# A change to a kernel

A Trainium2 kernel in raw Bass. Each change is traced through the code before it is run; then its result is given, and at the end why.

## The inputs

From the reference program:

~~~python
D_MODEL = 1024
BATCH = 1
SEQ = 256
DEPTH = 2
GRID_W = 64
CTX_LEN = 256
N_MIXERS = 3
MOD_CHUNKS = 6
NORM_EPS = 1e-6
SGU_CHUNK = 128
SGU_WIDTH = 2 * D_MODEL
SGU_GROUPS = 8
SGU_GROUP_DIM = SGU_WIDTH // SGU_GROUPS
POOL_WINDOWS = (2, 4, 8, 16)
POOL_WIDTH = D_MODEL
POOL_GROUPS = len(POOL_WINDOWS)
POOL_GROUP_DIM = POOL_WIDTH // POOL_GROUPS
HEAD_DIM = 128
N_Q_HEADS = D_MODEL // HEAD_DIM
N_KV_HEADS = 2
Q_PER_KV = N_Q_HEADS // N_KV_HEADS
AXIS_DIM = HEAD_DIM // 2
ROPE_THETA = 10000.0
ATTN_BLOCK = 128
PEER_HEADS = 8
PEER_KEYS = 128
PEER_EXPERTS = PEER_KEYS * PEER_KEYS
PEER_TOPK = 16
PEER_QDIM = 256
PEER_HALF = PEER_QDIM // 2
PEER_CHUNK = 128
kernel_name = 'hybrid_diffusion_sgu_pool_gqa_peer'
_drawn_inputs = setup_inputs
def setup_inputs(seed: int = 0) -> dict:
    key = jax.random.key(seed)
    ks = iter(jax.random.split(key, 32))
    def nrm(shape, scale):
        return jax.random.normal(next(ks), shape, jnp.float32) * scale
    d = D_MODEL
    n_sgu = len(range(0, DEPTH, N_MIXERS))
    n_pool = len(range(1, DEPTH, N_MIXERS))
    n_attn = len(range(2, DEPTH, N_MIXERS))
    qkv_w = (N_Q_HEADS + 2 * N_KV_HEADS) * HEAD_DIM
    return {
        'x': nrm((BATCH, SEQ, d), 1.0),
        'c': nrm((BATCH, d), 1.0),
        'ctx': nrm((BATCH, CTX_LEN, d), 1.0),
        'c_ctx': nrm((d,), 1.0),
        'ada_w': nrm((DEPTH, d, MOD_CHUNKS * d), 0.5 * d ** -0.5),
        'ada_b': nrm((DEPTH, MOD_CHUNKS * d), 0.02),
        'norm1_g': 1.0 + nrm((DEPTH, d), 0.05),
        'norm2_g': 1.0 + nrm((DEPTH, d), 0.05),
        'sgu_w_in': nrm((n_sgu, d, 2 * SGU_WIDTH), d ** -0.5),
        'sgu_v_gain': 1.0 + nrm((n_sgu, SGU_WIDTH), 0.05),
        'sgu_w_s': nrm((n_sgu, SGU_GROUPS, SGU_CHUNK, SGU_CHUNK), SGU_CHUNK ** -0.5),
        'sgu_b_s': 1.0 + nrm((n_sgu, SGU_GROUPS, SGU_CHUNK), 0.05),
        'sgu_w_out': nrm((n_sgu, SGU_WIDTH, d), SGU_WIDTH ** -0.5),
        'pool_w_in': nrm((n_pool, d, POOL_WIDTH), d ** -0.5),
        'pool_w_grp': nrm((n_pool, POOL_GROUPS, POOL_GROUP_DIM, POOL_GROUP_DIM), POOL_GROUP_DIM ** -0.5),
        'pool_scale': 1.0 + nrm((n_pool, POOL_WIDTH), 0.05),
        'pool_w_out': nrm((n_pool, POOL_WIDTH, d), POOL_WIDTH ** -0.5),
        'attn_w_qkv': nrm((n_attn, d, qkv_w), d ** -0.5),
        'attn_q_gain': 1.0 + nrm((n_attn, HEAD_DIM), 0.05),
        'attn_k_gain': 1.0 + nrm((n_attn, HEAD_DIM), 0.05),
        'attn_w_o': nrm((n_attn, N_Q_HEADS * HEAD_DIM, d), (N_Q_HEADS * HEAD_DIM) ** -0.5),
        'peer_w_q': nrm((DEPTH, d, PEER_HEADS * PEER_QDIM), d ** -0.5),
        'peer_k1': nrm((DEPTH, PEER_HEADS, PEER_KEYS, PEER_HALF), PEER_HALF ** -0.5),
        'peer_k2': nrm((DEPTH, PEER_HEADS, PEER_KEYS, PEER_HALF), PEER_HALF ** -0.5),
        'peer_u': nrm((DEPTH, PEER_EXPERTS, d), d ** -0.5),
        'peer_v': nrm((DEPTH, PEER_EXPERTS, d), PEER_HEADS ** -0.5),
        'final_gain': 1.0 + nrm((d,), 0.05),
    }
def setup_inputs(seed=0):
    import zlib
    import numpy as np
    out = dict(_drawn_inputs(seed))
    spreads = {}
    factors = {'norm2_g': 2.966, 'sgu_v_gain': 4.01, 'sgu_b_s': 4.168, 'pool_scale': 4.04}
    for name, (base, spread) in spreads.items():
        noise = np.random.default_rng([zlib.crc32(name.encode()), seed]).standard_normal(out[name].shape)
        drawn = base * np.exp(spread * noise) if base else spread * noise
        out[name] = __import__('jax').numpy.asarray(drawn.astype(out[name].dtype))
    for name, factor in factors.items():
        out[name] = (out[name] * factor).astype(out[name].dtype)
    return out
~~~

## The kernel

This version passes the check below. Parts that the changes do not touch are left out, as marked.

~~~python
from contextlib import ExitStack
import concourse.bass as bass
import numpy as np
from concourse import mybir
P = 128
D = 1024
KT = D // P
T = 256
TT = T // P
LAYERS = 2
CHUNKS = 6
EPS = 1e-6
SGU_W = 2048
SGU_FT = SGU_W // P
SGU_G = 8
# ... lines 16 to 18 left out
HK = HEADS * TOPK
# ... lines 20 to 22 left out
RAW = 4
BANKS = 4
HALF = 512
# ... lines 26 to 32 left out
BASE = {}
TOTAL = 0
for _name, _layer, _tiles in STREAM:
    BASE[_name, _layer] = TOTAL
    TOTAL += _tiles
def build(nc, xt_d, c_d, ada_d, adab_d, n1_d, n2_d, fg_d, w_in_d, vg_d, ws_d, bs_d, w_out_d, p_in_d, p_grp_d,
# ... lines 39 to 42 left out
    ds = bass.ds
# ... lines 44 to 50 left out
    with ctx:
        def sb(name, shape, dt=fp32, at=None):
            return (at or ctx).enter_context(nc.sbuf_tensor(name, shape, dt))
        def sem(name):
            return ctx.enter_context(nc.semaphore(name))
        XT = sb("XT", [P, KT, T])
        with ExitStack() as one:
            raw = [sb(f"raw{s}", [P, KT * P], at=one) for s in range(RAW)]
        wL = [sb(f"wL{s}", [P, KT * P], f32r) for s in range(RAW)]
        wH = [sb(f"wH{s}", [P, KT * P], f32r) for s in range(RAW)]
# ... lines 61 to 64 left out
        hH, hL = hX[:, :, 0, :], hX[:, :, 1, :]
# ... lines 66 to 89 left out
        eps = sb("eps", [P, 1])
        mean_w = sb("mean_w", [P, P])
        ident = sb("ident", [P, P])
        iota = sb("iota", [P, KEYS])
        tick = sb("tick", [P, 8])
        ssq = sb("ssq", [P, 8])
        ssum = sb("ssum", [P, TT])
        vstd = sb("vstd", [P, TT])
# ... lines 98 to 102 left out
        with ExitStack() as mix:
            UV = sb("UV", [P, 32, T], at=mix)
            gH = sb("gH", [P, SGU_FT, T], f32r, at=mix)
            gL = sb("gL", [P, SGU_FT, T], f32r, at=mix)
            vtok = sb("vtok", [P, TT, SGU_W], at=mix)
            sq = sb("sq", [P, KT, T], at=mix)
            hf = sb("hf", [P, KT, T], at=mix)
            bs = sb("bs", [P, SGU_G, P], at=mix)
            ws = sb("ws", [P, SGU_G, P], at=mix)
# ... lines 112 to 118 left out
        with ExitStack() as ad:
# ... lines 120 to 123 left out
            acc_s = sb("acc_s", [P, 3, D], at=ad)
# ... lines 125 to 133 left out
            S = sb("S", [P, TT, 2 * HEADS, KEYS], at=tk)
# ... lines 135 to 150 left out
        ring = [ctx.enter_context(nc.psum_tensor(f"ring{b}", [P, 512], fp32)) for b in range(BANKS)]
        O = [ctx.enter_context(nc.psum_tensor(f"O{b}", [P, 512], fp32)) for b in range(4)]
# ... lines 153 to 155 left out
        s_small = sem("s_small")
# ... lines 157 to 163 left out
        s_acc = sem("s_acc")
        s_modp = sem("s_modp")
        s_mod = sem("s_mod")
        s_raw = [sem(f"s_raw{x}") for x in range(RAW)]
        s_h = sem("s_h")
        s_l0 = sem("s_l0")
        s_l1 = sem("s_l1")
        s_low = sem("s_low")
        s_low_p = sem("s_low_p")
        s_pe = sem("s_pe")
        s_bank_a = sem("s_bank_a")
        s_bank_v = sem("s_bank_v")
        s_res = sem("s_res")
        s_sq = sem("s_sq")
        s_ms = sem("s_ms")
        s_std = sem("s_std")
# ... lines 180 to 191 stand in the diff
        s_vn = sem("s_vn")
        s_mixed = sem("s_mixed")
        s_sv = sem("s_sv")
        s_gf = sem("s_gf")
        s_gH = sem("s_gH")
        s_gL = sem("s_gL")
# ... lines 198 to 215 left out
        s_vstep = sem("s_vstep")
        s_out = sem("s_out")
        block = ctx.enter_context(nc.Block())
        def pool_bank(n):
            return (O[0], O[1], O[2], O[3], ring[2], ring[3], O[0], O[1])[n]
        def score_bank(b, tt):
            return O[2 * (b % 2) + tt]
# ... lines 223 to 228 stand in the diff
        FIRST, SMALL = 16 * len(first_loads), 16 * len(small_loads)
        NORMS = 2 * LAYERS + 1
        ADA_FRONT, ADA_U0, ADA_V0, ADA_U1 = 2 * KT, 5 * KT, 6 * KT, 11 * KT
        ADA_U = (ADA_U0, ADA_U1)
        ADA_END = 12 * KT
        ADA_SLOTS = tuple(s for s in range(12) if s % 3 < 2)
# ... lines 235 to 237 left out
        W_V, W_U, W_OUT = BASE["w_v", 0], BASE["w_u", 0], BASE["w_out", 0]
# ... lines 239 to 242 left out
        HALVES = (0, BASE["p_in", 1] - BASE["u", 0])
# ... lines 244 to 246 left out
        def _(sp):
            def load(src, base, i, s, first=False):
                if not first:
                    sp.wait_ge(s_pe, 4 * i + (base + s - 3))
                tile = src[s] if first else src[ds(4 * i + s, 1)]
                sp.dma_start(raw[s % RAW][:, :], tile).then_inc(s_raw[s % RAW], 16)
            def load_ada(place, m):
                sp.wait_ge(s_acc, m - len(place) + 1)
                sp.dma_start(place[m % len(place)][:, :], ada_d[m]).then_inc(s_ada[m % 4], 16)
            def load_ada_v(x, k):
                sp.wait_ge(s_acc, KT * x + (ADA_V0 + k - 3))
                sp.dma_start(ada_v[k % 4][:, :], ada_d[ds(KT * x + (ADA_V0 + k), 1)]).then_inc(s_ada[k % 4], 16)
            for dst, src in first_loads:
                sp.dma_start(dst, src).then_inc(s_first, 16)
            for m in range(ADA_FRONT):
                sp.dma_start(ada_f[m][:, :], ada_d[(m + KT) % ADA_FRONT]).then_inc(s_front[m], 16)
# ... lines 263 to 316 left out
            for p in range(4):
                sp.wait_ge(s_hf, p + 1)
                sp.dma_start(out_d[:, 2 * p:2 * p + 2, :], hf[:, 2 * p:2 * p + 2, :]).then_inc(s_out, 16)
            sp.wait_ge(s_out, 64)
        @block.gpsimd
        def _(pool):
            pool.memset(ident[:, :], 0.0).then_inc(s_const, 1)
            pool.memset(mean_w[:, :], 1.0 / D).then_inc(s_const, 1)
            pool.memset(eps[:, :], EPS).then_inc(s_const, 1)
# ... lines 326 to 328 left out
            pool.wait_ge(s_const, 5)
            pool.affine_select(out=ident[:, :], in_=ident[:, :], compare_op=ALU.not_equal, fill=1.0, base=0,
                               pattern=[[-1, P]], channel_multiplier=1).then_inc(s_const, 1)
            def low_second(base, i, s, n=1):
                pool.wait_ge(s_h, 4 * i + (base + s + 1))
                nc.gpsimd.tensor_tensor(wL[s % RAW][:, HALF:], raw[s % RAW][:, HALF:], wH[s % RAW][:, HALF:].bitcast(fp32),
# ... lines 335 to 342 stand in the diff
                nc.gpsimd.tensor_tensor(wL[s % RAW][:, :], raw[s % RAW][:, :], wH[s % RAW][:, :].bitcast(fp32),
                                        ALU.subtract).then_inc(s_low_p, 1)
            for layer in range(LAYERS):
                base, end = (0, BASE["p_in", 1])[layer], BASE["u", layer]
                if layer == 0:
                    front_low(0)
# ... lines 349 to 358 left out
                if layer == 0:
                    pool.wait_ge(s_h, BASE["p_in", 1] + 3)
                    pool.wait_ge(s_acc, ADA_U1)
                    pool.dma_start(UV[:, 0:8, :], p_grp_d).then_inc(s_late, 16)
                    pool.wait_ge(s_pe, BASE["v", 0] + 116)
# ... lines 364 to 366 left out
        def _(act):
            def split_high(base, i, s):
                act.wait_ge(s_raw[s % RAW], 16 * i + (base + s) // 4 * 16 + 16)
                nc.scalar.activation(wH[s % RAW][:, :], raw[s % RAW][:, :], ACT.Copy).then_inc(s_h, 1)
            def ahead(base, i, s):
                split_high(base, i, s + 3)
            def square(j):
                return nc.scalar.activation(sq[:, j, :], XT[:, j, :], ACT.Square).then_inc(s_sq, 1)
            def root(n):
                act.wait_ge(s_ms, n + 1)
                for tt in range(TT):
                    nc.scalar.activation(std[:, tt:tt + 1], O[tt][:, 0:1], ACT.Sqrt, bias=eps[:, :]).then_inc(s_std, 1)
# ... lines 379 to 386 stand in the diff
                if n < NORMS - 1:
                    for k in range(KT):
# ... lines 389 to 394 stand in the diff
            def warm():
                nc.scalar.activation(tick[:, 6:7], eps[:, :], ACT.Gelu)
            def warm_root():
                nc.scalar.activation(tick[:, 6:7], eps[:, :], ACT.Sqrt)
            act.wait_ge(s_first, FIRST)
            nc.scalar.activation(csT[:, :], csT[:, :], ACT.Silu).then_inc(s_silu, 1)
            act.wait_ge(s_const, 6)
            warm_root()
            act.wait_ge(s_x, 16)
            for j in range(KT):
                square(j)
            act.wait_ge(s_const, 6)
            norm(0)
# ... lines 408 to 440 stand in the diff
                            if 0 < 2 * j + kk < 15:
                                ahead(W_OUT, j // 2, 2 * (j % 2) + kk)
                            if j == 0 and kk:
                                warm_root()
                        if j:
                            act.wait_ge(s_bank_v, 4 + j)
# ... lines 447 to 449 left out
                else:
# ... lines 451 to 456 left out
                    for j in range(KT):
                        ahead(base, j // 4, j % 4)
                        act.wait_ge(s_pe, base + j + 1)
# ... lines 460 to 558 left out
                for tt in range(TT):
                    nc.scalar.activation(otok[:, tt, 0:512], O[2 * tt][:, :], ACT.Copy).then_inc(s_oc_a, 1)
                act.wait_ge(s_pe, base + EXP_TILES)
                nc.scalar.activation(otok[:, 1, 512:1024], O[3][:, :], ACT.Copy).then_inc(s_oc_a, 1)
# ... lines 563 to 567 left out
        def _(dve):
            steps = [0]
            def step(ins):
                steps[0] += 1
                ins.then_inc(s_vstep, 1)
                return steps[0]
            def after(n):
                dve.wait_ge(s_vstep, n)
            def low_first(base, i, s, n=1):
                width = D if base < W_OUT and base + 4 * i + s < W_OUT else HALF
# ... lines 578 to 587 stand in the diff
                                        ALU.subtract).then_inc(s_low, 1)
            def ahead(base, i, s):
                low_first(base, i, s + 2)
            def ahead_whole(base, i, s):
                low_tile(base, i, s + 2)
            def add_ada(sums, x, tile, m, k):
                a, w = sums[:, x, :], csT[:, k:k + 1]
                if k == 0:
                    nc.vector.tensor_scalar(a, tile[:, :], w, None, ALU.mult).then_inc(s_acc, 1)
                else:
                    dve.wait_ge(s_acc, m)
                    nc.vector.scalar_tensor_tensor(a, tile[:, :], w, a, ALU.mult, ALU.add).then_inc(s_acc, 1)
# ... lines 600 to 602 left out
            def ada_tile(place, sums, x, m):
                dve.wait_ge(s_ada[m % 4], 16 * ((m - ADA_FRONT) // 4 + 1))
                add_ada(sums, x, place[m % len(place)], m, m % KT)
            def ada_tile_v(x, k):
                dve.wait_ge(s_ada[k % 4], 32 * x + 16 * ((ADA_V0 - ADA_FRONT + k) // 4 + 1))
                a, t, w = acc_v[:, ds(x, 1), :].rearrange("p a d -> p (a d)"), ada_v[k % 4][:, :], csT[:, k:k + 1]
                if k == 0:
                    nc.vector.tensor_scalar(a, t, w, None, ALU.mult).then_inc(s_acc, 1)
                else:
                    dve.wait_ge(s_acc, KT * x + (ADA_V0 + k))
                    nc.vector.scalar_tensor_tensor(a, t, w, a, ALU.mult, ALU.add).then_inc(s_acc, 1)
            def modulations(n, chunks, bank, norms, unit=None):
                lo, hi = chunks[0] * KT, (chunks[-1] + 1) * KT
                dve.wait_ge(s_modp, n)
                last = step(nc.vector.tensor_tensor(mod[:, lo:hi], bank[:, 0:hi - lo], adab[:, lo:hi], ALU.add))
                after(last)
                if unit is not None:
                    last = step(nc.vector.tensor_scalar(mod[:, lo:hi], mod[:, lo:hi], unit, None, ALU.mult))
                for m in norms:
                    gain = (n1, n2)[m % 2]
                    last = step(nc.vector.scalar_tensor_tensor(gs[:, m, :], modcol(m // 2, 3 * (m % 2) + 1), 1.0,
                                                               gain[:, m // 2 * KT:m // 2 * KT + KT], ALU.add, ALU.mult))
                after(last)
                nc.vector.memset(tick[:, 0:1], 0.0).then_inc(s_mod, 1)
# ... lines 627 to 636 left out
            def norm(n):
# ... lines 638 to 641 left out
                if n == NORMS - 1:
                    for k in range(KT):
                        ins = nc.vector.scalar_tensor_tensor(hf[:, k, :], XT[:, k, :], fg[:, k:k + 1], O[2][:, 0:T], ALU.mult,
# ... lines 645 to 664 left out
            def window_ready(g):
# ... lines 666 to 669 left out
                half = float(1 << g)
# ... lines 671 to 676 left out
            nc.vector.memset(tick[:, 2:3], 0.0).then_inc(s_bank_a, 4)
# ... lines 678 to 681 left out
            modulations(1, (1,), O[3], (0,))
            for m in range(KT + 3, ADA_FRONT):
                ada_front(m)
                if m == ADA_FRONT - 2:
                    inverse_root(0)
            dve.wait_ge(s_x, 16)
            dve.wait_ge(s_rstd, 1)
# ... lines 689 to 706 stand in the diff
                    def gate_tile(f):
                        dve.wait_ge(s_mixed, f + 1)
                        g = f // (SGU_FT // SGU_G)
                        nc.vector.scalar_tensor_tensor(
                            hf[:, f % 8, :].rearrange("p (c t) -> p c t", c=TT),
                            O[f % 4][:, 0:T].rearrange("p (c t) -> p c t", c=TT), vg[:, f:f + 1],
                            bs[:, g:g + 1, :].to_broadcast([P, TT, P]), ALU.mult, ALU.add).then_inc(s_sv, 1)
                    def gate_by(f):
                        dve.wait_ge(s_sv, f + 1)
                        dve.wait_ge(s_bank_a, 4 + SGU_FT + f + 1)
                        nc.vector.tensor_tensor(UV[:, SGU_FT + f, :], hf[:, f % 8, :], UV[:, f, :], ALU.mult)\
                            .then_inc(s_gf, 1)
                    def gated_low(f):
                        dve.wait_ge(s_gH, f + 1)
                        nc.vector.tensor_tensor(gL[:, f, :], UV[:, SGU_FT + f, :], gH[:, f, :].bitcast(fp32),
                                                ALU.subtract).then_inc(s_gL, 1)
                    for t in range(16):
                        ahead(W_U, t // 4, t % 4)
# ... lines 725 to 760 stand in the diff
                                ahead(W_OUT, j // 2, 2 * (j % 2) + s)
                            if 2 * j + s - 1 in ADA_W_OUT:
                                ada_tile(ada_o, acc_s, 2, m)
                                m += 1
                        dve.wait_ge(s_pe, W_OUT + 4 * (j // 2) + 3 + j % 2)
                        residual(0, 2, j, ring[j % 4]).then_inc(s_bank_v, 1)
                else:
                    base = BASE["p_in", 1]
                    W = PAD + T + PAD
# ... lines 770 to 773 left out
                    def pooled_low(n):
                        dve.wait_ge(s_gH, SGU_FT + n + 1)
                        f = POOL_ORDER[n]
                        nc.vector.scalar_tensor_tensor(gL[:, n, :], pool_bank(n)[:, 0:T], ps[:, f:f + 1],
                                                       gH[:, n, :].bitcast(fp32), ALU.mult, ALU.subtract).then_inc(s_gL, 1)
                    def pool(j):
# ... lines 780 to 784 left out
                        lo, hi, cur = 1, W - 1, 0
                        for m in range(1, g + 1):
                            r = 1 << (m - 1)
                            lo, hi = lo + r, hi - r
# ... lines 789 to 794 left out
                        nc.vector.tensor_tensor(pooled, pooled, z2[:, :, PAD:PAD + T], ALU.subtract).then_inc(s_pooled, 1)
# ... lines 796 to 826 left out
                def best_keys(m):
                    tt, j = m // 4 % 2, m // 8 * 4 + m % 4
# ... lines 829 to 836 left out
                def topk_step(n):
# ... lines 838 to 841 left out
                    elif n < 39:
                        tt, h = (n - 23) // 8, (n - 23) % 8
# ... lines 844 to 867 left out
                    elif n < 65:
                        group, part = (n - 41) // 3, (n - 41) % 3
                        tt, side, hh = group // 4, group // 2 % 2, group % 2
                        half = HK // 2
# ... lines 872 to 1038 left out
                dve.wait_ge(s_pe, base + EXP_TILES)
                nc.vector.tensor_copy(otok[:, 0, 512:1024], O[1][:, :]).then_inc(s_oc_v, 1)
                for j in range(KT):
                    if j % 2 == 0:
                        dve.wait_ge(s_ot, layer * 4 + j // 2 + 1)
                    residual(layer, 5, j, ring[j // 2], j % 2).then_inc(s_res, 1)
# ... lines 1045 to 1048 left out
        def _(pe):
            mm = nc.tensor.matmul
            def tile_product(base, i, s, bank, xH, xL, k0=0, first=True, last=True, pairs=None, whole=None, by_pool=None):
                if whole is not None:
                    pe.wait_ge(s_low, 4 * i + (base - WHOLE[whole] + s + 1))
                if by_pool is not None:
                    pe.wait_ge(s_low_p, 4 * i + (base - BY_POOL[by_pool] + s + 1))
                for k in range(KT):
                    if whole is None and by_pool is None and k % 4 == 0 and (k == 0 or base >= W_OUT):
                        pe.wait_ge((s_l0, s_l1)[k // 4], 4 * i + (base - HALVES[base >= BASE["p_in", 1]] + s + 1))
                    if pairs and k % 2 == 0:
                        pe.wait_ge(pairs[0], pairs[1] + pairs[2] * (k // 2 + 1))
                    a, b = wH[s % RAW][:, k * P:k * P + P], wL[s % RAW][:, k * P:k * P + P]
                    mm(bank[:, 0:T], a, xH[:, k0 + k, :], start=(first and k == 0), stop=False)
                    mm(bank[:, 0:T], a, xL[:, k0 + k, :], start=False, stop=False)
                    ins = mm(bank[:, 0:T], b, xH[:, k0 + k, :], start=False, stop=(last and k == KT - 1))
                ins.then_inc(s_pe, 1)
            def first_tiles(base, n, emptied, before, count):
                def high(t, k):
                    mm(ring[t][:, 0:T], wH[t][:, k * P:k * P + P], hH[:, k, :], start=(k == 0), stop=False)
                    mm(ring[t][:, 0:T], wL[t][:, k * P:k * P + P], hH[:, k, :], start=False, stop=False)
                def low(t, k):
                    ins = mm(ring[t][:, 0:T], wH[t][:, k * P:k * P + P], hL[:, k, :], start=False, stop=(k == KT - 1))
# ... lines 1072 to 1081 stand in the diff
                    if k % 4 == 0:
                        weights(k // 4, 2)
                    pe.wait_ge(s_hH, KT * n + k + 1)
                    for t in range(2):
                        high(t, k)
                    if count > 2 and k > 3:
                        if k == 4:
                            weights(0, 3)
                        high(2, k - 4)
                        low(2, k - 4)
                    pe.wait_ge(s_hin, KT * n + k + 1)
                    for t in range(2):
                        low(t, k)
                if count > 2:
                    weights(1, 3)
# ... lines 1097 to 1102 stand in the diff
                with pe.Fori(lo // 4, (tiles if hi is None else hi) // 4) as i:
                    for s in range(4):
                        pe.wait_ge(emptied, 4 * i + (before + s + 1))
                        tile_product(base, i, s, ring[s], hH, hL, **made)
            def mean(n, j):
                pe.wait_ge(s_sq, KT * n + j + 1)
                for tt in range(TT):
                    ins = mm(O[tt][:, 0:1], sq[:, j, tt * P:tt * P + P], mean_w[:, 0:1], start=(j == 0), stop=(j == KT - 1))
                if j == KT - 1:
                    ins.then_inc(s_ms, 1)
            def spread(n):
                pe.wait_ge(s_inv, n + 1)
                for tt in range(TT):
                    ins = mm(O[2][:, tt * P:tt * P + P], inv[:, tt:tt + 1].to_broadcast([P, P]), ident[:, :],
                             start=True, stop=True)
                ins.then_inc(s_rstd, 1)
            def keep_clock(n, bank=None):
                for _ in range(n):
                    mm((ring[3] if bank is None else bank)[:, 0:P], mean_w[:, :], ident[:, :], start=True, stop=True)
            def modulations(sums, lo, hi, summed, bank, signal=True):
                pe.wait_ge(s_acc, summed)
                for x in range(lo, hi):
                    for j in range(KT):
                        at = KT * (x - lo) + j
                        ins = mm(bank[:, at:at + 1], sums[:, x, j * P:j * P + P], ones[:, :], start=True, stop=True)
                if signal:
                    ins.then_inc(s_modp, 1)
            def mix_tile(f):
                if f == 0:
                    pe.wait_ge(s_vn, TT)
                if f >= 4:
# ... lines 1134 to 1140 stand in the diff
                pe.wait_ge(s_pooled, n // 2 + 1)
                if n == 3:
                    pe.wait_ge(s_mod, 7)
                if n in (4, 5):
                    pe.wait_ge(s_bank_v, 4 + KT + n + 3)
                if n > 5:
                    pe.wait_ge(s_gL, SGU_FT + n - 5)
                wg = UV[:, 0:8, :].rearrange("p a b -> p (a b)")
                for kk in range(2):
                    at, k = (2 * f + kk) * P, f // 2 * 2 + kk
                    ins = mm(pool_bank(n)[:, 0:T], wg[:, at:at + P], vtok[:, 0, k * T:k * T + T],
                             start=(kk == 0), stop=(kk == 1))
                ins.then_inc(s_pg, 1)
            def scores(layer, j):
                pe.wait_ge(s_bank_a, 4 + ACT_EVACS + ACT_PER_LAYER * layer + j + 1)
# ... lines 1156 to 1158 left out
                for tt in range(TT):
                    ins = mm(score_bank(b, tt)[:, j % 4 * P:j % 4 * P + P], UV[:, j, tt * P:tt * P + P],
                             keys[:, j % 2, j // 2, :], start=True, stop=True)
                    if j % 4 == 3:
                        ins.then_inc(s_sc, 1)
            pe.wait_ge(s_const, 6)
            pe.wait_ge(s_acc, 4)
# ... lines 1166 to 1169 left out
            keep_clock(6)
            pe.wait_ge(s_acc, ADA_FRONT - 3)
            keep_clock(5)
            spread(0)
            keep_clock(2)
            modulations(acc_f, 1, 2, ADA_FRONT, O[3][:, KT:])
# ... lines 1176 to 1217 stand in the diff
                                     pairs=(s_gL, KT * kk, 2) if t in (0, 2) else None)
                        if kk and i:
                            mean(1, j - 2)
                        if t == 13:
                            pe.wait_ge(s_sv, SGU_FT)
                            modulations(acc_s, 2, 3, ADA_U0, O[3])
                else:
                    first_tiles(BASE["p_in", 1], 2, s_bank_v, KT, 3)
# ... lines 1226 to 1228 left out
                            tile_product(BASE["p_in", 1], j // 4, j % 4, ring[j % 4], hH, hL)
# ... lines 1230 to 1265 left out
                def grids(i, x, band):
                    pe.wait_ge(s_one, 2 * i + ((2 * layer + band) * NGRP + x + 1))
                    for t in range(GRP):
                        grid = (O, ring)[band][x][:, t * BAND:(t + 1) * BAND]
                        for part in range(2):
                            ins = mm(grid, oneB[x][:, t, :], oneA[x][:, t, part, :], start=(part == 0), stop=(part == 1))
# ... lines 1272 to 1275 left out
                for a in range(3):
                    for tt in range(TT):
                        ins = nc.tensor.transpose(O[a][:, tt * P:tt * P + P], sel[:, a, tt, :], ident[:, :])
# ... lines 1279 to 1287 left out
                def wide_product(base, i, s, bank):
                    pe.wait_ge(s_low, 4 * i + (base - WHOLE[layer] + s + 1))
                    for k in range(KT):
                        mm(bank[:, :], wH[s][:, k * P:k * P + P], hX[:, k, :, :].rearrange("p two t -> p (two t)"),
                           start=(k == 0), stop=False)
                        ins = mm(bank[:, 0:T], wL[s][:, k * P:k * P + P], hH[:, k, :], start=False, stop=(k == KT - 1))
# ... lines 1294 to 1310 left out
                def values(i, s, first=False, last=False):
                    pe.wait_ge(s_gL2, 4 * i + (layer * EXP_TILES + s + 1))
                    pe.wait_ge(s_low, 4 * i + (base - WHOLE[layer] + s + 1))
                    for half in range(2):
                        high = wH[s][:, half * HALF:half * HALF + HALF]
                        low = wL[s][:, half * HALF:half * HALF + HALF]
                        for tt in range(TT):
# ... lines 1318 to 1322 left out
                            ins = mm(o[:, :], b, high, start=False, stop=last)
# ... lines 1324 to 1347 left out
                if layer == 0:
                    pe.wait_ge(s_mod, 6)
                    keep_clock(4, ring[3])
                for j in range(KT):
                    if j == 0:
                        pe.wait_ge(s_oc_a, (TT + 1) * layer + TT)
                    if j == 4:
                        pe.wait_ge(s_oc_a, (TT + 1) * (layer + 1))
                        pe.wait_ge(s_oc_v, layer + 1)
                    for tt in range(TT):
                        ins = nc.tensor.transpose(ring[j // 2][:, (j % 2) * T + tt * P:(j % 2) * T + tt * P + P],
                                                  otok[:, tt, j * P:j * P + P], ident[:, :])
                    if j % 2:
                        ins.then_inc(s_ot, 1)
# ... lines 1362 to 1368 left out
def tiles_of(w, n_in):
    n = w.shape[-1]
    w = w.reshape(n_in, KT, P, n // P, P).transpose(3, 0, 2, 1, 4)
    return np.ascontiguousarray(w.reshape(n // P * n_in, P, KT * P))
def kernel(**inputs):
    import concourse.bacc as bacc
    from concourse.bass_utils import run_bass_kernel_spmd
# ... lines 1376 to 1381 stand in the diff
        "ada": np.ascontiguousarray(a["ada_w"].reshape(LAYERS, KT, P, CHUNKS, D).transpose(0, 3, 1, 2, 4)
                                    .reshape(LAYERS * CHUNKS * KT, P, D)),
        "adab": cols(a["ada_b"]),
# ... lines 1385 to 1391 stand in the diff
        "w_out": np.ascontiguousarray(tiles_of(a["sgu_w_out"][0], 2).reshape(KT // 2, 2, 2, P, D)
                                      .transpose(0, 2, 1, 3, 4).reshape(2 * KT, P, D)),
        "p_in": tiles_of(a["pool_w_in"][0], 1)[POOL_ORDER],
        "p_grp": np.ascontiguousarray(
            a["pool_w_grp"][0].reshape(PG, 2, P, 2, P).transpose(2, 0, 3, 1, 4).reshape(P, 8, T)),
        "ps": cols(a["pool_scale"]),
        "p_out": tiles_of(a["pool_w_out"][0].reshape(KT, P, D)[POOL_ORDER].reshape(D, D), 1),
# ... lines 1399 to 1412 left out
~~~

## The check

Each version is built for the chip and then run in the instruction-level simulator with its race detector on. The run must end, and the outputs must be finite and agree with the reference within bounds. A version can fail by a data race, a semaphore race, a deadlock, NaN or inf, wrong values, a read of memory that it has not written, or a refusal by the build. The simulator fills memory that was never written with NaN and refuses most reads of bytes that still belong to an earlier tile. The race detector takes semaphore waits and drains, with what follows from them, as order. Queue order serves between TensorE's matmuls and transposes, except in the row-tile case below; on another engine it does not order a compute instruction's write after an earlier compute instruction's read, whatever the distance. It also counts as data races, when nothing orders them, two engines on one PSUM bank and 32-partition quadrant, reads included; two matmuls from different row tiles of one tiling mode into one bank and quadrant; and two Pool instructions in which different Q7 cores both read or both write the same 16 partitions, the cores being counted from each operand's start partition. A wait on an engine's compute instruction covers its earlier compute instructions. Most reads of SBUF or PSUM bytes last written under another tensor's name are refused, padding included.

## Change 1, to the kernel above

~~~diff
--- before.py
+++ after.py
@@ -180,12 +180,10 @@
         s_inv = sem("s_inv")
         s_rstd = sem("s_rstd")
         s_first_l = sem("s_first_l")
-        s_first_r = sem("s_first_r")
         s_xn = sem("s_xn")
         s_hf = sem("s_hf")
         s_hH = sem("s_hH")
         s_hin = sem("s_hin")
-        s_vt = sem("s_vt")
         s_vc = sem("s_vc")
         s_ssq = sem("s_ssq")
         s_vstd = sem("s_vstd")
@@ -223,6 +221,10 @@
         def modcol(layer, chunk, j=0, n=KT):
             at = (layer * CHUNKS + chunk) * KT + j
             return mod[:, at:at + n]
+        wsn = sq[:, :, :].rearrange("p a b -> p (a b)").rearrange("p (c n) -> p c n", c=TT)
+        MIX_AT = {3: (0, 1), 4: (2, 3), 5: (4, 5), 6: (6, 7), 8: (8, 9), 11: (10, 11), 13: (12, 13), 14: (14, 15)}
+        HIGH_AT = {8: (0, 1), 9: (2, 3), 10: (4, 5), 11: (6, 7), 12: (8,), 13: (9, 10), 14: (11,), 15: (12, 13)}
+        LOW_AT = {9: (0, 1), 10: (2, 3), 11: (4, 5), 12: (6, 7), 13: (8,), 14: (9, 10), 15: (11,)}
         first_loads = [(csT[:, :], c_d), (adab[:, :], adab_d), (n1[:, :], n1_d)]
         small_loads = [(n2[:, :], n2_d), (fg[:, :], fg_d), (vg[:, :], vg_d), (ps[:, :], ps_d), (bs[:, :, :], bs_d),
                        (ws[:, :, :], ws_d)]
@@ -335,8 +337,9 @@
                                         ALU.subtract).then_inc(s_l1, n)
             def front_low(s):
                 pool.wait_ge(s_h, s + 1)
-                nc.gpsimd.tensor_tensor(wL[s][:, 0:HALF], raw[s][:, 0:HALF], wH[s][:, 0:HALF].bitcast(fp32),
-                                        ALU.subtract).then_inc(s_first_l, 1)
+                for at in (0, HALF):
+                    nc.gpsimd.tensor_tensor(wL[s][:, at:at + HALF], raw[s][:, at:at + HALF],
+                                            wH[s][:, at:at + HALF].bitcast(fp32), ALU.subtract).then_inc(s_first_l, 1)
             pool.wait_ge(s_acc, ADA_FRONT)
             def low_whole(base, i, s):
                 pool.wait_ge(s_h, 4 * i + (base + s + 1))
@@ -379,8 +382,8 @@
             def norm(n):
                 root(n)
                 if n == 0:
-                    for s in range(3):
-                        split_high(0, 0, s)
+                    split_high(W_V, 0, 0)
+                    split_high(W_V, 0, 1)
                     act.wait_ge(s_mod, 2)
                 elif n % 2:
                     split_high(BASE["w_q", n // 2], 0, 2)
@@ -389,6 +392,8 @@
                         act.wait_ge(s_xn, KT * n + k + 1)
                         nc.scalar.activation(hH[:, k, :], sq[:, k, :], ACT.Identity,
                                              bias=modcol(n // 2, 3 * (n % 2), k, 1)).then_inc(s_hH, 1)
+                        if n == 0 and k in (3, 7):
+                            split_high(W_V, 0, 2 + k // 4)
             def gated_high(f, count):
                 act.wait_ge(s_gf, count)
                 nc.scalar.activation(gH[:, f, :], UV[:, SGU_FT + f, :], ACT.Copy).then_inc(s_gH, 1)
@@ -408,33 +413,36 @@
             for layer in range(LAYERS):
                 if layer == 0:
                     warm()
-                    with act.Fori(0, 16 // 4) as i:
-                        for s in range(4):
-                            ahead(W_V, i, s)
-                            act.wait_ge(s_pe, 4 * i + (W_V + s + 1))
-                            nc.scalar.activation(UV[:, ds(4 * i + (SGU_FT + s), 1), :], ring[s][:, 0:T], ACT.Gelu)\
-                                .then_inc(s_bank_a, 1)
+                    def tokens_out(g):
+                        act.wait_ge(s_pe, W_V + 4 * g + 4)
+                        for c in range(TT):
+                            nc.scalar.activation(vtok[:, c, g * HALF:g * HALF + HALF], ring[g % 2 * 2 + c][:, :], ACT.Gelu)\
+                                .then_inc(s_bank_a, 2)
+                        for c in range(TT):
+                            act.wait_ge(s_bank_a, 4 + 4 * g + 2 * c + 2)
+                            nc.scalar.activation((sq, hf)[c][:, 2 * g:2 * g + 2, :].rearrange("p a b -> p (a b)"),
+                                                 vtok[:, c, g * HALF:g * HALF + HALF], ACT.Square,
+                                                 accum_out=ssq[:, 4 * c + g:4 * c + g + 1]).then_inc(s_vc, 1)
+                    for t in range(1, 16):
+                        if t % 4 == 0:
+                            tokens_out(t // 4 - 1)
+                        ahead(W_V, t // 4, t % 4)
                     for t in range(16):
+                        if t == 0:
+                            tokens_out(3)
+                            act.wait_ge(s_ssq, 1)
+                            nc.scalar.activation(vstd[:, :], ssum[:, :], ACT.Sqrt, bias=eps[:, :], scale=1.0 / SGU_W)\
+                                .then_inc(s_vstd, 1)
                         ahead(W_U, t // 4, t % 4)
                         act.wait_ge(s_pe, W_U + t + 1)
                         nc.scalar.activation(UV[:, t, :], ring[t % 4][:, 0:T], ACT.Gelu).then_inc(s_bank_a, 1)
-                        if t < 8:
-                            c, f = t // 4, t % 4
-                            act.wait_ge(s_vt, t + 1)
-                            nc.scalar.activation(vtok[:, c, f * 512:f * 512 + 512], O[f][:, :], ACT.Copy)
-                            nc.scalar.activation((sq, hf)[c][:, 2 * f:2 * f + 2, :].rearrange("p a b -> p (a b)"), O[f][:, :], ACT.Square,
-                                                 accum_out=ssq[:, t:t + 1]).then_inc(s_vc, 1)
                         if t == 8:
-                            act.wait_ge(s_ssq, 1)
-                            nc.scalar.activation(vstd[:, :], ssum[:, :], ACT.Sqrt, bias=eps[:, :], scale=1.0 / SGU_W)\
-                                .then_inc(s_vstd, 1)
-                        if t > 10:
-                            for f in (2 * (t - 11), 2 * (t - 11) + 1):
-                                gated_high(f, f + 1)
-                    for f in range(10, SGU_FT):
-                        if f == 14:
-                            ahead(W_OUT, 0, 0)
-                        gated_high(f, f + 1)
+                            act.wait_ge(s_acc, ADA_FRONT + 2 * KT)
+                        for f in HIGH_AT.get(t, ()):
+                            gated_high(f, f + 1)
+                    gated_high(14, 15)
+                    ahead(W_OUT, 0, 0)
+                    gated_high(15, 16)
                     act.wait_ge(s_small, SMALL)
                     for j in range(KT):
                         for kk in range(2):
@@ -578,10 +586,6 @@
                 dve.wait_ge(s_h, 4 * i + (base + s + 1))
                 nc.vector.tensor_tensor(wL[s % RAW][:, 0:width], raw[s % RAW][:, 0:width],
                                         wH[s % RAW][:, 0:width].bitcast(fp32), ALU.subtract).then_inc(s_l0, n)
-            def front_rest(s):
-                dve.wait_ge(s_h, s + 1)
-                nc.vector.tensor_tensor(wL[s][:, HALF:], raw[s][:, HALF:], wH[s][:, HALF:].bitcast(fp32),
-                                        ALU.subtract).then_inc(s_first_r, 1)
             def low_tile(base, i, s):
                 dve.wait_ge(s_h, 4 * i + (base + s + 1))
                 nc.vector.tensor_tensor(wL[s % RAW][:, :], raw[s % RAW][:, :], wH[s % RAW][:, :].bitcast(fp32),
@@ -689,18 +693,19 @@
             for k in range(4):
                 scaled(0, k)
             modulations(2, (0,), O[3][:, KT:], ())
-            front_rest(0)
             for k in range(KT):
                 if k < 4:
                     scaled(0, k + 4)
                 low_h(0, k)
-                if k == 1:
-                    front_rest(1)
+                if k == 3:
+                    low_first(W_V, 0, 2, 3)
+            low_first(W_V, 0, 3)
             for layer in range(LAYERS):
                 if layer == 0:
                     m = ADA_FRONT
                     for t in range(16):
-                        low_first(W_V, t // 4, t % 4 + 2, 1 if t else 3)
+                        if t > 1:
+                            low_first(W_V, t // 4, t % 4 + 2)
                         if t in ADA_W_V:
                             ada_tile(ada_s, acc_s, m // KT - 2, m)
                             m += 1
@@ -725,36 +730,34 @@
                         if t < 8:
                             ada_tile(ada_s, acc_s, m // KT - 2, m)
                             m += 1
-                        if t == 7:
+                        if t == 0:
                             dve.wait_ge(s_vc, 8)
                             nc.vector.tensor_reduce(ssum[:, :], ssq[:, :].rearrange("p (c f) -> p c f", c=TT), AX.X,
                                                     ALU.add).then_inc(s_ssq, 1)
-                        if t == 8:
+                        if t == 1:
+                            dve.wait_ge(s_small, SMALL)
                             dve.wait_ge(s_vstd, 1)
                             after(step(nc.vector.reciprocal(ssum[:, :], vstd[:, :])))
                             for c in range(TT):
-                                nc.vector.tensor_scalar(vtok[:, c, :], vtok[:, c, :], ssum[:, c:c + 1], None, ALU.mult)\
-                                    .then_inc(s_vn, 1)
+                                nc.vector.tensor_scalar(wsn[:, c, :], ws[:, :, :].rearrange("p g t -> p (g t)"),
+                                                        ssum[:, c:c + 1], None, ALU.mult).then_inc(s_vn, 1)
                         if t == 10:
-                            dve.wait_ge(s_small, SMALL)
                             modulations(3, (2, 3), O[3], ())
-                        if t > 9:
-                            f = 2 * (t - 10)
+                        for f in MIX_AT.get(t, ()):
                             gate_tile(f)
-                            gate_tile(f + 1)
-                            gate_by(f)
-                            gate_by(f + 1)
-                        if t > 11:
-                            gated_low(2 * (t - 12))
-                            gated_low(2 * (t - 12) + 1)
-                    for f in range(12, SGU_FT):
-                        gate_tile(f)
-                        gate_by(f)
-                        gated_low(f - 4)
-                    for f in range(12, SGU_FT):
-                        if f == 13:
-                            ahead(W_OUT, 0, 0)
-                        gated_low(f)
+                        if t == 3:
+                            gate_by(0)
+                        if t > 2:
+                            gate_by(t - 2)
+                        for f in LOW_AT.get(t, ()):
+                            gated_low(f)
+                    gate_by(14)
+                    gated_low(12)
+                    gate_by(15)
+                    gated_low(13)
+                    ahead(W_OUT, 0, 0)
+                    gated_low(14)
+                    gated_low(15)
                     for j in range(KT):
                         for s in range(2):
                             if j or s:
@@ -1072,10 +1075,7 @@
                     if k == KT - 1:
                         ins.then_inc(s_pe, 1)
                 def weights(half, tiles):
-                    if n == 0:
-                        pe.wait_ge((s_first_l, s_first_r)[half], 2)
-                    else:
-                        pe.wait_ge((s_l0, s_l1)[half], base - HALVES[base >= BASE["p_in", 1]] + tiles)
+                    pe.wait_ge((s_l0, s_l1)[half], base - HALVES[base >= BASE["p_in", 1]] + tiles)
                 for t in range(count):
                     pe.wait_ge(emptied, before + t + 1)
                 for k in range(KT):
@@ -1097,6 +1097,30 @@
                     for k in range(4, KT):
                         high(2, k)
                         low(2, k)
+            def gate_part(g, s):
+                if g > 1 and s == 0:
+                    pe.wait_ge(s_bank_a, 4 * g)
+                if g:
+                    pe.wait_ge(s_l0, W_V + 4 * g + s + 1)
+                for kk in range(2):
+                    k = 2 * s + kk
+                    high, low = wH[s][:, kk * HALF:kk * HALF + HALF], wL[s][:, kk * HALF:kk * HALF + HALF]
+                    banks = ring[g % 2 * 2:g % 2 * 2 + TT]
+                    if g == 0:
+                        if k < 4:
+                            pe.wait_ge(s_first_l, k + 1)
+                        elif kk == 0:
+                            pe.wait_ge(s_l0, s + 1)
+                        pe.wait_ge(s_hH, k + 1)
+                    for tt in range(TT):
+                        a = hH[:, k, tt * P:tt * P + P]
+                        mm(banks[tt][:, :], a, high, start=(k == 0), stop=False)
+                        mm(banks[tt][:, :], a, low, start=False, stop=False)
+                    if g == 0:
+                        pe.wait_ge(s_hin, k + 1)
+                    for tt in range(TT):
+                        ins = mm(banks[tt][:, :], hL[:, k, tt * P:tt * P + P], high, start=False, stop=(k == KT - 1))
+                ins.then_inc(s_pe, 1)
             def stage(name, layer, emptied, before, lo=0, hi=None, **made):
                 base = BASE[name, layer]
                 tiles = {n: t for n, l, t in STREAM}[name]
@@ -1134,7 +1158,7 @@
                     pe.wait_ge(s_sv, f - 3)
                 for c in range(TT):
                     ins = mm(O[f % 4][:, c * P:c * P + P], vtok[:, c, f * P:f * P + P],
-                             ws[:, f // (SGU_FT // SGU_G), :], start=True, stop=True)
+                             wsn[:, c, f // (SGU_FT // SGU_G) * P:f // (SGU_FT // SGU_G) * P + P], start=True, stop=True)
                 ins.then_inc(s_mixed, 1)
             def group_product(n):
                 f = POOL_ORDER[n]
@@ -1176,42 +1200,25 @@
             keep_clock(4)
             for layer in range(LAYERS):
                 if layer == 0:
-                    first_tiles(W_V, 0, s_bank_a, 0, 2)
-                    for t in (2, 3):
-                        pe.wait_ge(s_bank_a, t + 1)
-                        tile_product(W_V, 0, t, ring[t], hH, hL)
-                    stage("w_v", 0, s_bank_a, 0, lo=4)
                     for t in range(16):
-                        pe.wait_ge(s_bank_a, 16 + t + 1)
+                        gate_part(t // 4, t % 4)
+                    for t in range(16):
+                        pe.wait_ge(s_bank_a, (16, 16, 18, 20)[t] if t < 4 else 16 + t + 1)
                         tile_product(W_U, t // 4, t % 4, ring[t % 4], hH, hL)
-                        if t < 8:
-                            c, f = t // 4, t % 4
-                            if t == 0:
-                                pe.wait_ge(s_bank_a, 4 + 16)
-                            if t >= 4:
-                                pe.wait_ge(s_vc, t - 3)
-                            for q in range(4):
-                                ins = nc.tensor.transpose(O[f][:, q * P:q * P + P],
-                                                          UV[:, SGU_FT + 4 * f + q, c * P:c * P + P], ident[:, :])
-                            ins.then_inc(s_vt, 1)
                         if t == 9:
-                            pe.wait_ge(s_vc, 8)
+                            pe.wait_ge(s_sv, 8)
                             modulations(acc_s, 0, 1, ADA_FRONT + 2 * KT, O[3], signal=False)
                         if t == 10:
                             modulations(acc_s, 1, 2, ADA_FRONT + 2 * KT, O[3][:, KT:])
-                            pe.wait_ge(s_small, SMALL)
                         if t == 11:
                             pe.wait_ge(s_mod, 3)
-                        if t > 9:
-                            mix_tile(2 * (t - 10))
-                            mix_tile(2 * (t - 10) + 1)
-                    pe.wait_ge(s_bank_a, 4 + 16 + 14)
-                    for f in range(12, SGU_FT):
-                        mix_tile(f)
-                        keep_clock(1, ring[1])
+                        for f in MIX_AT.get(t, ()):
+                            mix_tile(f)
                     for t in range(2 * KT):
                         i, s = t // 4, t % 4
                         j, kk = 2 * i + s % 2, s // 2
+                        if t < 2:
+                            pe.wait_ge(s_bank_a, 4 + 16 + 13 + t)
                         if kk == 0:
                             pe.wait_ge(s_bank_v, j + 1)
                         tile_product(W_OUT, i, s, ring[j % 4], gH, gL, KT * kk, first=(kk == 0), last=(kk == 1),
@@ -1376,6 +1383,7 @@
     a = {k: np.asarray(v) for k, v in inputs.items()}
     def cols(w):
         return np.ascontiguousarray(w.reshape(-1, P).T)
+    w_gate = a["sgu_w_in"][0][:, SGU_W:].reshape(4, 2, P, 4, HALF).transpose(3, 0, 2, 1, 4).reshape(SGU_FT, P, KT * P)
     arrays = {
         "xt": np.ascontiguousarray(a["x"][0].reshape(T, KT, P).transpose(2, 1, 0)),
         "c": cols(a["c"]),
@@ -1385,7 +1393,7 @@
         "n1": cols(a["norm1_g"]),
         "n2": cols(a["norm2_g"]),
         "fg": cols(a["final_gain"]),
-        "w_in": tiles_of(a["sgu_w_in"][0], 1),
+        "w_in": np.concatenate([tiles_of(a["sgu_w_in"][0][:, :SGU_W], 1), w_gate]),
         "vg": cols(a["sgu_v_gain"]),
         "ws": np.ascontiguousarray(a["sgu_w_s"][0].transpose(2, 0, 1)),
         "bs": np.ascontiguousarray(np.broadcast_to(a["sgu_b_s"][0], (P, SGU_G, P))),
~~~

### Trace

1. The hunks.
- Semaphores: `s_first_r` and `s_vt` go.
- `wsn` is `sq` viewed as [P, 2, 1024]; tables `MIX_AT`, `HIGH_AT`, `LOW_AT` are new.
- Pool `front_low`: both halves of `wL[s]`, two increments of `s_first_l`.
- ACT `norm(0)`: splits tiles 0, 1 early, 2 and 3 after k = 3, 7.
- ACT layer 0: `tokens_out` reads `ring`, writes `vtok`, `sq`, `hf`, `ssq`; Sqrt moves to t = 0; new `s_acc` wait.
- DVE: `front_rest` goes; `low_first` for tiles 2, 3 moves up; `wsn` is written; the gate steps are rescheduled.
- PE: `gate_part`, `mix_tile` on `wsn`, new `s_bank_a` waits; transposes and `keep_clock(1, ring[1])` go.
- Host: `w_gate` layout.

2. Values. `w_gate` goes from (s, kk, P, g, 512) to (g, s, P, kk, 512), so tile 4g+s holds input blocks k = 2s+kk for columns of group g. `gate_part` uses `hH[:, k, tt*P:…]` as stationary and 512 weight columns as moving: a [128 tokens, 512] fp32 result, one bank, `start=(k == 0)` once per bank. `vtok[:, c, g*HALF:…]` receives it. `ssq[:, 4*c+g]` matches the reduce "p (c f)". The partition of `ws` is the source token, so scaling it by `ssum[:, c]` equals scaling `vtok`. The `wsn` slice for f = 15 is columns 896 to 1024, in range. The arithmetic agrees.

3. Weight tiles. `s_h` counts tiles 0, 1, 2 (k = 3), 3 (k = 7), then t = 1 gives tile 4 and t = 15 tile 18: in order. `s_l0` becomes 3 after tile 2, 4 after tile 3, and t = 2 gives tile 4. For g = 0, k = 0..3 wait `s_first_l` 1..4, and s = 2, 3 wait `s_l0` 3, 4. For g > 0 tile n waits n+1. The call `front_low(1)` is not printed; the old wait for 2 on `s_first_l` implies two calls. Can a slot be reloaded early? Load n waits `s_pe` n−3, and tile n−4 waited for its low part. Both Pool instructions start at partition 0, so each core keeps its partitions.

4. Start-up cycle? `low_first(W_V, 0, 2, 3)` needs `s_h` 3, which ACT gives after `s_xn` 4, produced before the loop. ACT k = 4..7 needs `scaled(0, k+4)` from DVE k = 0..3, each issued ahead of that wait. Tile 3's load waits for no `s_pe` count. Nothing circles.

5. `s_bank_a`. DVE adds 4; `tokens_out(g)` takes it to 6+4g, 8+4g; W_U tile t takes it to 21+t. Could ACT's increment precede DVE's 4? ACT waits `s_pe` 4, PE waited `s_hin`, a later DVE instruction than the memset, which is therefore covered. Bank reuse: g = 2 writes ring 0, 1 after 8 (g = 0 read), g = 3 writes ring 2, 3 after 12. W_U t = 0, 1 wait 16 (g = 2 read), t = 2 waits 18, t = 3 waits 20, t = 4 waits 21, t = 15 waits 32 (tile 11). Square waits 6+4g+2c for its own Gelu. Every count lands on the right reader.

6. W_OUT banks. t = 0 waits 33 (tile 12, ring 0), t = 1 waits 34 (ring 1). Ring 2 and 3 are written at t = 4, 5 with no such wait. At t = 2 `pairs=(s_gL, 8, 2)` reaches 16; `gated_low(15)` waited `s_gH` 16, which ACT issues after the Gelu of tile 15. That chain covers them.

7. O banks. Mixes 0..3 write O[0..3]; earlier readers (`root(0)`, `scaled`, `modulations(2…)`) lie before `s_hH` and `s_hin`. From f = 4, `s_sv` f−3 frees the bank. O[3]: `gate_tile(7)` reads, PE t = 9 waits `s_sv` 8, DVE reads after `s_modp` 3, PE t = 11 waits `s_mod` 3 before mix 11. Two engines never meet there.

8. `sq` and `wsn`. ACT's first Square overwrites `sq` after `s_pe` 4, behind `s_hH` 8 and `s_hin` 8. DVE writes all of `wsn` after `s_vstd`, which follows all eight Squares, under the name `sq`. PE reads after `s_vn` 2. The later `square(j)` stands behind `s_bank_v` 5+j, a residual after W_OUT matmuls, which follow the mixes on PE.

9. `hf` on DVE: `gate_tile(f)` overwrites what `gate_by(f−8)` read, and queue order does not count. Tiles 8, 9 (t = 8): `gate_by(5)` waited `s_sv` 6, and `gate_tile(5)` follows `gate_by(0)`, `gate_by(1)`. Tiles 10..13: `gate_by(8)` at t = 10 waited for `gate_tile(8)`, later than `gate_by(5)`. Tiles 14, 15: `gate_by(10)` waited for `gate_tile(10)` of t = 11, later than `gate_by(7)` of t = 9. ACT's Squares into `hf` are behind `s_vc` 8. All eight overwrites are ordered.

10. Progress in W_U. DVE t = 0 needs `s_h` 19, given before `tokens_out(3)`; then `s_vc`, `s_ssq`, `s_vstd`, `s_vn` run in line, and PE needs `s_vn` only after tile 3, whose low part opens DVE t = 1. `gate_tile` at t needs PE tile t, whose low came at t−2. `gated_high(7)` (t = 11) needs `gate_by(7)` (t = 9); `gated_high(13)` (t = 15) needs DVE t = 15, which needs the split of ACT t = 14. `gated_low(0)` at t = 9 needs ACT t = 8, hence `s_acc` 32, reached by DVE t = 7 if `ADA_W_V` has at least eight entries, as PE's unchanged wait for 32 requires. The tail order 14, 12, 15, 13 has each producer ahead of its waiter.

11. `s_small`. DVE now waits at t = 1, not t = 10; PE inherits it through `s_vn`. PE can reach `s_pe` 20 meanwhile. The place of the small loads in SP's queue is left out.

12. Shared bytes. The `ad` tensors overlay the `mix` tensors; their offsets are left out. `gH` is now written from t = 8, behind `s_acc` 32, and `gL` inherits that through `s_gH`. `gL[8]` comes at t = 13, after `s_modp` 3. `vtok` is written earlier, yet after `s_hin`, which follows the front accumulation.

13. Weighing. No printed line gives a race, a cycle or a wrong index. The riskiest new access is `gate_tile(14)` and `gate_tile(15)` overwriting `hf`, closed by `dve.wait_ge(s_sv, f + 1)` in `gate_by(10)`. What stays open lies in unprinted lines: the earlier `s_small` wait and the overlay. The version should pass.

Verdict before the run: it passes the check (chance of passing: 80 in 100).

### Result

The version passed the check. It also gave the right result on a Trainium2 chip.

## Why change 1 passed

A near version failed with a data race:

~~~text
PsumBankConflict: PSUM bank conflict (core 0): DVE READ(O3) and the earlier PE WRITE(O3) both use PSUM bank 7, partitions 0-31, and nothing orders them: the earlier instruction is PE instruction #559 and engine DVE is only synchronized with PE instructions through #555.
Prior Instruction I-7848 :  PE Matmult out=[dt.float32@O3_set+128:[[512, 128], [1, 128]]] in=[dt.float32@sq_set+1664:[[2048, 128], [1, 128]], dt.float32@vtok_set+3456:[[4096, 128], [1, 128]]] start_tensor_calc=True stop_tensor_calc=True tile_size=(128, 128) tile_position=(0, 0)  update:S[s_mixed]++1
[cut]
~~~

From that version to this one:

~~~diff
--- before.py
+++ after.py
@@ -223,5 +223,5 @@
             return mod[:, at:at + n]
         wsn = sq[:, :, :].rearrange("p a b -> p (a b)").rearrange("p (c n) -> p c n", c=TT)
-        MIX_AT = {3: (0, 1), 4: (2, 3), 5: (4, 5), 6: (6, 7), 8: (8, 9), 10: (10, 11), 12: (12, 13), 14: (14, 15)}
+        MIX_AT = {3: (0, 1), 4: (2, 3), 5: (4, 5), 6: (6, 7), 8: (8, 9), 11: (10, 11), 13: (12, 13), 14: (14, 15)}
         HIGH_AT = {8: (0, 1), 9: (2, 3), 10: (4, 5), 11: (6, 7), 12: (8,), 13: (9, 10), 14: (11,), 15: (12, 13)}
         LOW_AT = {9: (0, 1), 10: (2, 3), 11: (4, 5), 12: (6, 7), 13: (8,), 14: (9, 10), 15: (11,)}
@@ -743,5 +743,5 @@
                                                         ssum[:, c:c + 1], None, ALU.mult).then_inc(s_vn, 1)
                         if t == 10:
-                            modulations(3, (2, 3), O[3][:, T:], ())
+                            modulations(3, (2, 3), O[3], ())
                         for f in MIX_AT.get(t, ()):
                             gate_tile(f)
@@ -1207,7 +1207,10 @@
                         tile_product(W_U, t // 4, t % 4, ring[t % 4], hH, hL)
                         if t == 9:
-                            modulations(acc_s, 0, 1, ADA_FRONT + 2 * KT, O[3][:, T:], signal=False)
+                            pe.wait_ge(s_sv, 8)
+                            modulations(acc_s, 0, 1, ADA_FRONT + 2 * KT, O[3], signal=False)
                         if t == 10:
-                            modulations(acc_s, 1, 2, ADA_FRONT + 2 * KT, O[3][:, T + KT:])
+                            modulations(acc_s, 1, 2, ADA_FRONT + 2 * KT, O[3][:, KT:])
+                        if t == 11:
+                            pe.wait_ge(s_mod, 3)
                         for f in MIX_AT.get(t, ()):
                             mix_tile(f)
~~~

The tightest place is `O[3]`, which serves mixes 3, 7, 11, 15 and the modulation sums. The deciding rule is in the Trainium skill, PSUM — Partial Sum Buffer: two engines on one bank and quadrant collide even at disjoint columns. The message applies the same rule.

The near version moved the sums to `O[3][:, T:]`, beside the mix columns, dropped `pe.wait_ge(s_mod, 3)` and ran `10: (10, 11)`. The named matmul is `mix_tile(11)`, c = 1: `vtok_set+3456` = 2048 + 11·128, `sq_set+1664` = 1024 + 5·128, output `O3_set+128`. DVE is synchronized through #555, four instructions before #559, which fits the last `modulations` matmul (`s_modp`) followed by two matmuls each for mixes 10 and 11. The reader is the `tensor_tensor` in `modulations(3, (2, 3), …)`: it waits only for `s_modp` 3, while `gate_tile(11)`, the next reader of `O[3]`, waits `s_mixed` 12, which covers the named matmul.

The passing version uses the bank in turns. `pe.wait_ge(s_sv, 8)` puts the sums after `gate_tile(7)` has read. `11: (10, 11)` puts mix 11 behind `if t == 11: pe.wait_ge(s_mod, 3)`; `s_mod` rises on a memset issued after `after(last)`, so the read has ended. The same wait protected the bank before the change, when mix 3 came at t = 11.

The near version also lacked the `s_sv` 8 wait, but that opens no second conflict: `tile_product` at t = 9 waits on `s_l0` for the low part that DVE issues at its t = 7, after `gate_tile(7)` at t = 6, and this wait covers the read.

The trace in hindsight. Step 7 decided it: it followed `O[3]` through `s_sv` 8, `s_modp` 3 and "`s_mod` 3 before mix 11", and the last of these is the wait whose absence made the near version fail. Step 13 ranked the `hf` overwrite as riskiest; its chain in step 9 recounts correctly, but the near run broke at `O[3]`.

Left-out lines carried step 3 (the `front_low(1)` call), step 8 (the later `square(j)`), step 10 (at least eight entries in `ADA_W_V`), step 11 (the place of the small loads) and step 12 (the overlay offsets). The pass settles the last two doubts: the earlier `s_small` wait does not block, and the detector found no race in the overlay.

To carry over. When a change reschedules matmuls into a PSUM bank that also holds another result, list every writer and reader of that bank in turn and find a semaphore wait in both directions. Separate columns of one bank and quadrant do not replace the wait.
